# A change to a kernel

A Trainium2 kernel in raw Bass. Each change is traced through the code before it is run; then its result is given, and at the end why.

## The inputs

From the reference program:

~~~python
D_MODEL = 1024
BATCH = 1
SEQ = 1024
DEPTH = 2
DEC_BATCH = 8
DEC_SEQ = 4
PAST_LEN = 8192
PAGE_SIZE = 128
MIX_WIDTH = D_MODEL
MLA_DIM = MIX_WIDTH // 2
RWKV_DIM = MIX_WIDTH // 4
CONV_DIM = MIX_WIDTH - MLA_DIM - RWKV_DIM
MLA_HEADS = 8
MLA_V_DIM = MLA_DIM // MLA_HEADS
MLA_NOPE_DIM = 64
MLA_ROPE_DIM = 32
MLA_Q_RANK = 192
MLA_KV_RANK = 128
ROPE_THETA = 10000.0
ATTN_SCALE = (MLA_NOPE_DIM + MLA_ROPE_DIM) ** -0.5
Q_BLOCK = 128
RWKV_HEAD_DIM = 64
RWKV_HEADS = RWKV_DIM // RWKV_HEAD_DIM
DECAY_LORA = 64
ICLR_LORA = 64
GATE_LORA = 128
GN_EPS = 64e-5
CONV_WIDTH = 3
MLA_PROJ = MLA_Q_RANK + MLA_KV_RANK + MLA_ROPE_DIM
RWKV_PROJ = 3 * RWKV_DIM + DECAY_LORA + ICLR_LORA + GATE_LORA
CONV_PROJ = 3 * CONV_DIM
IN_COLS = MLA_PROJ + RWKV_PROJ + CONV_PROJ
N_GROUPS = 4
EXPERTS_PER_GROUP = 8
N_EXPERTS = N_GROUPS * EXPERTS_PER_GROUP
TOP_K = 2
EXPERT_FF = 256
MOE_BLOCK = 128
ALPHA = (2 * DEPTH) ** 0.25
BETA = (8 * DEPTH) ** -0.25
LN_EPS = 1e-5
RMS_EPS = 1e-6
~~~

The reference program's inputs, by name, type and shape:

~~~text
x_prompt: float32 [1, 1024, 1024]
x_sample: float32 [8, 4, 1024]
cache_ckv: float32 [2, 640, 128, 128]
cache_krope: float32 [2, 640, 128, 32]
state_wkv: float32 [2, 8, 4, 64, 64]
state_shift: float32 [2, 8, 1024]
state_conv: float32 [2, 8, 2, 256]
page_table: int32 [8, 64]
ln_in_g: float32 [1024]
ln_in_b: float32 [1024]
w_in: float32 [2, 1024, 2144]
g_qn: float32 [2, 192]
w_uq: float32 [2, 192, 8, 96]
g_kvn: float32 [2, 128]
w_uk: float32 [2, 128, 8, 64]
w_uv: float32 [2, 128, 8, 64]
mu_shift: float32 [2, 1024]
w0: float32 [2, 256]
w_decay: float32 [2, 64, 256]
a0: float32 [2, 256]
w_iclr: float32 [2, 64, 256]
w_gate_out: float32 [2, 128, 256]
k_k: float32 [2, 256]
k_a: float32 [2, 256]
r_k: float32 [2, 4, 64]
lnx_g: float32 [2, 256]
lnx_b: float32 [2, 256]
conv_w: float32 [2, 3, 256]
w_out: float32 [2, 1024, 1024]
ln1_g: float32 [2, 1024]
ln1_b: float32 [2, 1024]
w_group_router: float32 [2, 1024, 4]
b_group_router: float32 [2, 4]
w_expert_router: float32 [2, 1024, 32]
b_expert_router: float32 [2, 32]
w_exp_gate: float32 [2, 32, 1024, 256]
w_exp_up: float32 [2, 32, 1024, 256]
w_exp_down: float32 [2, 32, 256, 1024]
ln2_g: float32 [2, 1024]
ln2_b: float32 [2, 1024]
~~~

## The kernel

This version passes the check below. Parts that the changes do not touch are left out, as marked.

~~~python
from contextlib import ExitStack
import math
import numpy as np
import concourse.bass as bass
from concourse import mybir
F32 = mybir.dt.float32
I32 = mybir.dt.int32
ACT = mybir.ActivationFunctionType
ALU = mybir.AluOpType
AX = mybir.AxisListType
ds = bass.ds
L, D, P = 2, 1024, 128
SEQ, NB, NT = 1024, 8, 4
NPT = SEQ // P
TILES = NPT + 1
WS = NB * NT
# ... lines 17 to 27 left out
NE, FF, BLK = 32, 256, 64
NBLK = -(-TOK * 2 // BLK) - 1 + NE
NPAIR = NBLK // 2
CAP = NBLK * BLK
A_SLOTS, B_SLOTS = 2, 4
SLOT, SLOT0 = 6144, 0
SKIP = L * NE * P
# ... lines 35 to 46 left out
C_HSEL = C_EYE + 64
C_SEL4 = C_HSEL + 2
C_NEWM = C_SEL4 + 32
C_ROWM = C_NEWM + NB * WS
C_REV = C_ROWM + NB
C_VALID = C_REV + NE
C_PMOD = C_VALID + TILES
C_MH = C_PMOD + 1
C_OWNA, C_OWNB, C_PREVB = (C_MH + 1 + NPAIR * k for k in range(3))
# ... lines 56 to 62 stand in the diff
Q_END = Q_TOK + 2 * TILES
def routing_constants():
    c = np.zeros((P, Q_END), np.float32)
    c[:, Q_COL:Q_COL + P] = np.arange(P) - P
# ... lines 67 to 75 left out
def constants():
    c = np.zeros((P, C_END), np.float32)
# ... lines 78 to 93 left out
    c[:, C_SEL4:C_SEL4 + 32] = r % 32 == np.arange(32)
# ... lines 95 to 101 left out
    c[:, C_REV:C_REV + NE] = NE - np.arange(NE)
# ... lines 103 to 106 left out
    pair = np.arange(NPAIR)
    c[:, C_OWNA:C_OWNA + NPAIR] = SLOT0 + SLOT * (pair % A_SLOTS)
    c[:, C_OWNB:C_OWNB + NPAIR] = SLOT0 + SLOT * (A_SLOTS + pair % B_SLOTS)
    c[:, C_PREVB:C_PREVB + NPAIR] = SLOT0 + SLOT * (A_SLOTS + (pair - 1) % B_SLOTS)
# ... lines 111 to 116 stand in the diff
    freq = (np.float32(10000.0) ** (-np.arange(16, dtype=np.float32) / np.float32(16))).astype(np.float32)
    ang = (pos[:, None] * freq).astype(np.float32).astype(np.float64)
    t = np.zeros((TILES * P, 64), np.float32)
    t[:TOK, 0:16] = t[:TOK, 16:32] = np.cos(ang)
    t[:TOK, 32:48] = -np.sin(ang)
    t[:TOK, 48:64] = np.sin(ang)
    return t.reshape(TILES, P, 64)
# ... lines 124 to 128 left out
        self.sem, self.count, self.made = sem, {}, 0
    def plan(self, stage, steps):
        for s in steps:
            assert (stage, s) not in self.count, (stage, s)
            self.count[stage, s] = len(self.count) + 1
    def at(self, stage, step):
        return self.count[stage, step]
    def mark(self, stage, step):
        self.made += 1
        assert self.count[stage, step] == self.made, (stage, step, self.count[stage, step], self.made)
        return 1
# ... lines 140 to 163 left out
def plan(T):
    heads = range(NH)
    T["dve"].plan("init", ["zero", "idx"])
    for l in range(L + 1):
# ... lines 168 to 223 left out
        for n in range(TILES):
            T["pe"].plan(("out", l, n), ["q0"])
            if n:
                T["pe"].plan(("lg", l, n - 1), ["xT"])
# ... lines 228 to 230 left out
            T["act"].plan(("out", l, n), ["xT", "lg"])
            T["dve"].plan(("out", l, n), ["h0"])
            if n == TILES - 1:
                T["dve"].plan(("route", l), ["E6"])
            T["dve"].plan(("out", l, n), ["h1", "v", "x"])
            T["pool"].plan(("out", l, n), ["rstd"])
        T["pe"].plan(("lg", l, NPT), ["xT", "lg"])
# ... lines 238 to 252 stand in the diff
def build(nc, a, o, scratch):
    with ExitStack() as ctx:
        def sem(name):
            return ctx.enter_context(nc.semaphore(name))
        T = {n: Track(sem(n + "_done")) for n in "pe act dve pool pe_a act_a dve_a pool_a pe_b act_b dve_b pe_s act_s dve_s".split()}
        plan(T)
        pe_m, act_m, dve_m, pool_m, pe_a, act_a, dve_a, pool_a, pe_b, act_b, dve_b, pe_s, act_s, dve_s = T.values()
        three, four = range(3), range(4)
# ... lines 261 to 264 left out
        pd_out, pm_out = [sem(f"pd_out{u}") for u in four], [sem(f"pm_out{u}") for u in range(2)]
        xs_in, cv_in, row_in, rows_out, st_out = (sem(n) for n in ("xs_in", "cv_in", "row_in", "rows_out", "st_out"))
        mixA_out, mixS_out, mixC_out = sem("mixA_out"), sem("mixS_out"), sem("mixC_out")
        ckv_in, kr_in = [sem(f"ckv_in{u}") for u in four], [sem(f"kr_in{u}") for u in range(2)]
        rcst_in, w_out_s, ln1_in, mixT_in, hx_in, x_out = sem("rcst_in"), sem("w_out_s"), sem("ln1_in"), [sem(f"mixT_in{u}") for u in three], [sem(f"hx_in{u}") for u in three], sem("x_out")
        xb_in, yb_out = [sem("xb_in0"), sem("xb_in1")], sem("yb_out")
        guA_in, dnA_in = ([sem(f"{n}A_in{u}") for u in range(A_SLOTS)] for n in ("gu", "dn"))
        guB_in, dnB_in = ([sem(f"{n}B_in{u}") for u in range(B_SLOTS)] for n in ("gu", "dn"))
        def sb(name, shape, dt=F32, scope=ctx):
            return scope.enter_context(nc.sbuf_tensor(name, shape, dt))
        cst = sb("cst", [P, C_END])
        ident, ones = cst[:, C_ID:C_ID + P], cst[:, C_ONES:C_ONES + P]
# ... lines 277 to 279 left out
        gates, m8, den, rden, negm = sb("gates", [P, 2, TILES]), sb("m8", [P, 8]), sb("den", [P, 8]), sb("rden", [P, 8]), sb("negm", [P, 8])
        gn, ss, bon = sb("gn", [P, 16]), sb("ss", [P, 4]), sb("bon", [P, 4])
        smax, snmx, sneg, sden, sdn = sb("smax", [P, 8]), sb("snmx", [32, 8]), sb("sneg", [P, 8]), sb("sden", [P, 8]), sb("sdn", [32, 8])
# ... lines 283 to 289 stand in the diff
        with ExitStack() as s:
            c_a, c_b, c_x, c_h = ([sb(f"c_{n}{u}", [P, D], scope=s) for u in three] for n in "abxh")
            lnr = sb("lnr", [P, 2 * D], scope=s)
            w_in = sb("w_in", [P, 8, COLS], scope=s)
            hTg, hTs = [sb(f"hT{g}", [P, 8, 512], scope=s) for g in range(2)], sb("hTs", [P, 8, WS], scope=s)
# ... lines 295 to 318 left out
        with ExitStack() as s:
            w_out = sb("w_out", [P, 8, D], scope=s)
            o_mixT, o_h = ([sb(f"o_{n}{u}", [P, D], scope=s) for u in three] for n in ("mixT", "h"))
            o_x, o_xT, lnr1 = sb("o_x", [P, D], scope=s), sb("o_xT", [P, D], scope=s), sb("lnr1", [P, 2 * D], scope=s)
            wr, lg = sb("wr", [P, 8, 36], scope=s), sb("lg", [P, TILES, 36], scope=s)
            r_t = [sb(f"r_t{k}", [P, 288], scope=s) for k in range(12)]
            r_pos, r_cnt, r_be = sb("r_pos", [P, 6 * TILES], scope=s), sb("r_cnt", [P, NE, NCB], scope=s), sb("r_be", [64, 64], scope=s)
# ... lines 326 to 335 stand in the diff
        X = [grams[:, 512 * k:512 * k + 512].rearrange("p (h t) -> p h t", h=4) for k in range(10)]
        gD, gDT, gX, gXT, gN, gM, gB, gK, gR, gRT = X
        wukT = grams[0:64, 0:8 * KR]
# ... lines 339 to 356 left out
        ps = ctx.enter_context(nc.psum_tensor("ps", [P, 4096], F32))
        pA, pB, pC, pD = (ps[:, 1024 * k:1024 * k + 1024] for k in range(4))
        bank = [ps[:, 512 * k:512 * k + 512] for k in range(8)]
        K, Q = bank[:4], bank[4:]
# ... lines 361 to 363 left out
        def bc(t, shape):
            return t.unsqueeze(len(shape) - 1).to_broadcast(shape)
# ... lines 366 to 375 left out
        xd, mixd, ybd, pd, pm = (scratch[n] for n in ("xd", "mixd", "ybd", "pd", "pm"))
        block = ctx.enter_context(nc.Block())
        @block.sync
        def _(sp):
# ... lines 380 to 391 left out
            def load_state(l):
                for dst, src in ((vec[:], "vec"), (shp[:].rearrange("p f t -> p (f t)"), "shp"), (cvs[:], "cvs")):
                    sp.dma_start(dst, a[src][l]).then_inc(state_in, 16)
                sp.dma_start(rows[:], a["rows"][l:l + 1].to_broadcast([P, R_END])).then_inc(state_in, 16)
            def load_norm(l):
                if l:
                    sp.wait_ge(act_m.sem, act_m.at(("moe", l - 1), f"dn{NPAIR - 1}"))
                    sp.wait_ge(dve_m.sem, dve_m.at(("moe", l - 1), f"yb{NPAIR - 1}"))
                    sp.wait_ge(yb_out, 16 * NPAIR * l)
                gb = ("ln_in", 0) if l == 0 else ("ln2", l - 1)
                sp.dma_start(lnr[:], a[gb[0]][gb[1]:gb[1] + 1].to_broadcast([P, 2 * D])).then_inc(lnr_in, 16)
# ... lines 403 to 415 left out
            def store_rows_in(l, t):
                W = P if t < NPT else WS
                sp.wait_ge(act_m.sem, act_m.at(("proj", l), f"M{t}"))
# ... lines 419 to 454 left out
            def begin_output(l):
# ... lines 456 to 464 left out
                for k in range(1, 7):
                    sp.dma_start(w_out[:, k, :], a["w_out"][l][:, D * k:D * k + D]).then_inc(w_out_s, 16)
# ... lines 467 to 474 left out
            sp.dma_start(cst[:], a["cst"]).then_inc(consts_in, 16)
            sp.dma_start(flat(pidx), a["pidx"]).then_inc(consts_in, 16)
            for l in range(L):
# ... lines 478 to 518 left out
                for k in (0, 7):
                    sp.dma_start(w_out[:, k, :], a["w_out"][l][:, D * k:D * k + D]).then_inc(w_out_s, 16)
                sp.wait_ge(mixC_out, 16 * TILES * (l + 1))
                sp.wait_ge(pe_b.sem, pe_b.at(("satt", l, NB - 1), "v2"))
                sp.dma_start(lnr1[:], a["ln1"][l:l + 1].to_broadcast([P, 2 * D])).then_inc(ln1_in, 16)
# ... lines 524 to 542 left out
                sp.wait_ge(dve_m.sem, dve_m.at(("route", l), "rows"))
                if l + 1 < L:
                    sp.wait_ge(act_m.sem, act_m.at(("moe", l), "dn8"))
# ... lines 546 to 554 left out
        def _(pool):
            def rsqrt(x, shape):
                mh = cst[:shape[0], C_MH:C_MH + 1]
                return pool.tensor_tensor(x, x, mh.to_broadcast(shape), ALU.pow)
# ... lines 559 to 576 left out
            def pages(l, b, g):
                u = g
                pool.indirect_dma_start(flat(ckvr[u]), None, a["cache_ckv"],
                                        bass.IndirectOffsetOnAxis(ap=pidx[:, l, 4 * b + g:4 * b + g + 1], axis=0)).then_inc(ckv_in[u], 16)
            def ropes(l, b, g):
                pool.indirect_dma_start(krr[g % 2][:], None, a["cache_kr"],
                                        bass.IndirectOffsetOnAxis(ap=pidx[:, l, 4 * b + g:4 * b + g + 1], axis=0)).then_inc(kr_in[g % 2], 16)
# ... lines 584 to 596 left out
                ropes(l, b, 2)
                pool.wait_ge(pe_b.sem, pe_b.at(k, "k4"))
                ropes(l, b, 3)
            def rows_in(l, p):
# ... lines 601 to 611 stand in the diff
                    return
                if p >= B_SLOTS:
                    pool.wait_ge(pe_m.sem, pe_m.at(("moe", l), f"gu{p - B_SLOTS + 1}"))
                fetch(wB[p % B_SLOTS][:, 0:4096], w_gu, rowB, p, guB_in[p % B_SLOTS])
            def guA(l, p):
                if p >= NPAIR:
                    return
                if p >= A_SLOTS:
                    pool.wait_ge(pe_m.sem, pe_m.at(("moe", l), f"gu{p - A_SLOTS}"))
                fetch(wA[p % A_SLOTS][:, 0:4096], w_gu, rowA, p, guA_in[p % A_SLOTS])
            def dnB(l, p):
                if p >= NPAIR:
                    return
                if p >= B_SLOTS:
                    pool.wait_ge(pe_m.sem, pe_m.at(("moe", l), f"dn{p - B_SLOTS + 1}"))
                fetch(wB[p % B_SLOTS][:, 4096:SLOT], w_dn, rowB, p, dnB_in[p % B_SLOTS])
            def dnA(l, p):
                if p >= NPAIR:
                    return
                if p >= A_SLOTS:
                    pool.wait_ge(pe_m.sem, pe_m.at(("moe", l), f"dn{p - A_SLOTS}"))
                fetch(wA[p % A_SLOTS][:, 4096:SLOT], w_dn, rowA, p, dnA_in[p % A_SLOTS])
            def gather(l, t):
                if t >= 3:
                    pool.wait_ge(dve_m.sem, dve_m.at(("norm", l, t - 3), "v"))
                for k, c in enumerate((c_a, c_b)):
                    pool.indirect_dma_start(c[t % 3][:], None, ybd[:], bass.IndirectOffsetOnAxis(ap=dga[:, TILES * k + t:TILES * k + t + 1], axis=0)).then_inc(ya_in[t % 3], 16)
            for t in range(TILES):
                ln_root(("norm", 0, t))
            for l in range(L):
# ... lines 642 to 657 left out
                pool.wait_ge(dve_m.sem, dve_m.at(("route", l), "rows"))
                guB(l, 0)
                guA(l, 0)
                pool.wait_ge(dve_m.sem, dve_m.at(("route", l), "ids"))
# ... lines 662 to 690 left out
        def _(pe):
            def tr(out, in_, w=P):
                s = w if isinstance(w, slice) else slice(0, w)
                return pe.transpose(out, in_, ident[s, s])
            def mm(out, lhsT, rhs, start, stop):
                return pe.matmul(out, lhsT, rhs, start=start, stop=stop, skip_group_check=True)
            def transposed_rows(l, t):
                W = P if t < NPT else WS
                pe.wait_ge(dve_m.sem, dve_m.at(("norm", l, t), "x"))
                if t >= 2:
                    pe.wait_ge(act_m.sem, act_m.at(("proj", l), f"h{t - 2}"))
                elif l:
                    pe.wait_ge(act_m.sem, act_m.at(("moe", l - 1), f"dn{NPAIR - 1}"))
# ... lines 704 to 707 left out
            def feature(l, g, f):
# ... lines 709 to 713 left out
                if f == 0:
                    pe.wait_ge(act_m.sem, act_m.at(("proj", l), f"h{4 * g + 3}"))
# ... lines 716 to 720 left out
            def latent_rows(l, t):
                if t >= 2:
                    pe.wait_ge(act_m.sem, act_m.at(("proj", l), f"M{t - 2}"))
                elif l:
                    pe.wait_ge(dve_m.sem, dve_m.at(("moe", l - 1), f"yb{NPAIR - 1}"))
# ... lines 726 to 732 left out
            def sample_features(l):
                pe.wait_ge(act_m.sem, act_m.at(("proj", l), "h8"))
                pe.wait_ge(act_m.sem, act_m.at(("proj", l), f"F1.{NF - 2}"))
# ... lines 736 to 740 left out
            def sample_features_T(l):
                pe.wait_ge(act_m.sem, act_m.at(("proj", l), "Ft"))
# ... lines 743 to 772 left out
            class Tile:
# ... lines 774 to 905 left out
                def sq(self, r):
# ... lines 907 to 912 left out
                    x, xT = (gD, gDT) if r % 2 == 0 else (gX, gXT)
# ... lines 914 to 916 left out
                def rr(self, r):
# ... lines 918 to 921 left out
                    x, xT = (gX, gXT) if r % 2 == 0 else (gD, gDT)
# ... lines 923 to 1293 left out
            class Output:
# ... lines 1295 to 1318 left out
                def turned(self, n):
                    l = self.l
                    pe.wait_ge(dve_m.sem, dve_m.at(("out", l, n), "x"))
                    if n:
                        pe.wait_ge(act_m.sem, act_m.at(("out", l, n - 1), "lg"))
                    else:
                        pe.wait_ge(act_s.sem, act_s.at(("sfin", l), "a"))
                    for k in range(8):
                        m = tr(K23[:, k * P:k * P + P], o_x[:, k * P:k * P + P])
                    m.then_inc(pe_m.sem, pe_m.mark(("lg", l, n), "xT"))
                def logits(self, n):
                    l = self.l
                    pe.wait_ge(act_m.sem, act_m.at(("out", l, n), "xT"))
# ... lines 1332 to 1336 left out
            def last_slot(l, t):
# ... lines 1338 to 1345 left out
                tr(K[3][0:8, 0:P], smax[:])
                done(tr(K[3][0:8, P:2 * P], sden[:]), "m")
                out.products(4)
                for h in range(NH):
# ... lines 1350 to 1363 left out
                    if h == 0:
                        pe.wait_ge(dve_s.sem, dve_s.at(k, "w"))
                        done(tr(K[3][:, 256:264], sfd[:, 0:P], 8), "wT")
# ... lines 1367 to 1374 left out
                pe.wait_ge(dve_m.sem, dve_m.at(("route", l), "E6"))
                mm(rank[:, 0:7 * NE], cst[:, C_LT:C_LT + P], chosen[:, 0:7 * NE], True, False)
                mm(rank[:, NE:7 * NE], ones, before[:, NE:7 * NE], False, True)
                out.turned(TILES - 1)
                out.logits(TILES - 1)
                pe.wait_ge(dve_m.sem, dve_m.at(("route", l), "E7"))
                mm(rank[:, 8 * NE:9 * NE], cst[:, C_LT:C_LT + P], chosen[:, 8 * NE:9 * NE], True, False)
                mm(rank[:, 8 * NE:9 * NE], ones, before[:, 8 * NE:9 * NE], False, True)
                mm(rank[:, 7 * NE:8 * NE], ones, before[:, 7 * NE:8 * NE], True, False)
                mm(Q[1][:, 64:64 + NE], ones, before[:, 7 * NE:8 * NE], True, False)
                pe.wait_ge(dve_m.sem, dve_m.at(("route", l), "E8"))
                mm(rank[:, 7 * NE:8 * NE], cst[:, C_LT:C_LT + P], chosen[:, 7 * NE:8 * NE], False, True)
                mm(Q[1][:, 64:64 + NE], ones, chosen[:, 7 * NE:8 * NE], False, True).then_inc(pe_m.sem, pe_m.mark(("route", l), "rank"))
                pe.wait_ge(dve_m.sem, dve_m.at(("route", l), "diag"))
                mm(Q[1][:, 0:64], ones[0:64], r_be[:], True, True).then_inc(pe_m.sem, pe_m.mark(("route", l), "be"))
                for c in range(2 * TILES):
                    g = 32 * (c % 4)
                    if c in (0, 8):
                        pe.wait_ge(dve_m.sem, dve_m.at(("route", l), f"oh{c // 8}"))
# ... lines 1394 to 1420 stand in the diff
                    for c in range(2):
                        m = tr(pC[:, c * P:c * P + P], hid[:, c * P:c * P + P])
                    m.then_inc(pe_m.sem, pe_m.mark(k, f"hT{p}"))
                def dn(p, at):
                    pe.wait_ge(act_m.sem, act_m.at(k, f"hT{p}"))
                    if p:
                        pe.wait_ge(act_m.sem, act_m.at(k, f"dn{p - 1}"))
                        pe.wait_ge(dve_m.sem, dve_m.at(k, f"yb{p - 1}"))
                    pe.wait_ge(dnB_in[p % B_SLOTS], 16 * (l * (NPAIR // B_SLOTS) + p // B_SLOTS + 1))
                    pe.wait_ge(dnA_in[p % A_SLOTS], 16 * (l * (NPAIR // A_SLOTS) + p // A_SLOTS + 1))
                    for q in range(2):
                        for c in range(2):
                            w = 4096 + 1024 * c + 512 * q
# ... lines 1434 to 1443 stand in the diff
                    if p + 1 < NPAIR:
                        at = slot_of(p + 1)
# ... lines 1446 to 1453 stand in the diff
                project(l)
                sample_tile(l)
                first_slot(l)
# ... lines 1457 to 1461 left out
        def _(act):
            def cp(out, in_):
                return act.activation(out, in_, ACT.Copy)
            def load_x(l, t):
                src = a["x"] if l == 0 else xd
# ... lines 1467 to 1469 left out
            def scaled(l, t):
                act.wait_ge(x_in[t % 3], 16 * (l * 3 + t // 3 + 1))
                act.activation(c_x[t % 3][:], c_x[t % 3][:], ACT.Copy, scale=ALPHA).then_inc(act_m.sem, act_m.mark(("norm", l, t), "ax"))
# ... lines 1473 to 1477 left out
            def transposed_rows(l, t):
# ... lines 1479 to 1484 left out
                m.then_inc(act_m.sem, act_m.mark(("proj", l), f"h{t}"))
            def conv_feature(l, g, f):
# ... lines 1487 to 1489 left out
                cp(stage[n % 4][:], bank[4 + n % 2]).then_inc(act_m.sem, act_m.mark(("proj", l), f"F{g}.{f}"))
            def latent_rows(l, t):
# ... lines 1492 to 1494 left out
                cp(mst[t % 2][:W], bank[6 + t % 2][:W, 0:MLA]).then_inc(act_m.sem, act_m.mark(("proj", l), f"M{t}"))
            def sample_features(l):
                act.wait_ge(pe_m.sem, pe_m.at(("proj", l), "Ft"))
                act.wait_ge(zero_out, 48)
                for j in four:
                    n = min(512, (NF - 4 * j) * P)
                    m = cp(stage[4][32 * j:32 * j + 32, 0:n], bank[4][32 * j:32 * j + 32, 0:n])
                m.then_inc(act_m.sem, act_m.mark(("proj", l), "Ft"))
            def sample_features_T(l):
# ... lines 1504 to 1509 left out
                cp(cvss[:, 4:6], v3(bank[3], 2, WS)).then_inc(act_m.sem, act_m.mark(("proj", l), "Fs"))
# ... lines 1511 to 1843 left out
            class Output:
                def __init__(self, l):
                    self.l, self.at = l, 0
                def turned(self, n):
                    l, i = self.l, OUT_ORDER[n]
                    act.wait_ge(dve_m.sem, dve_m.at(("out", l, n), "x"))
                    act.dma_start(xd[i * P:i * P + P], o_x[:]).then_inc(x_out, 16)
                    act.wait_ge(pe_m.sem, pe_m.at(("lg", l, n), "xT"))
                    cp(o_xT[:], K23).then_inc(act_m.sem, act_m.mark(("out", l, n), "xT"))
                def logits(self, n):
                    l, i = self.l, OUT_ORDER[n]
                    act.wait_ge(pe_m.sem, pe_m.at(("lg", l, n), "lg"))
                    cp(lg[:, i, :], K[2][:, 0:36]).then_inc(act_m.sem, act_m.mark(("out", l, n), "lg"))
# ... lines 1857 to 1885 left out
            def output(l):
                k = ("route", l)
                act.wait_ge(dve_m.sem, dve_m.at(k, "E8"))
                act.activation(r_g[:, 0:36], r_g[:, 0:36], ACT.Exp).then_inc(act_m.sem, act_m.mark(k, "e1"))
# ... lines 1890 to 1898 stand in the diff
                def hT(p):
                    act.wait_ge(pe_m.sem, pe_m.at(k, f"hT{p}"))
                    cp(hidT[:], pC[:, 0:256]).then_inc(act_m.sem, act_m.mark(k, f"hT{p}"))
                def dn(p):
                    act.wait_ge(pe_m.sem, pe_m.at(k, f"dn{p}"))
                    act.wait_ge(yb_out, 16 * (l * NPAIR + p))
                    cp(yb[:, 512:1024], pD[:, 512:1024]).then_inc(act_m.sem, act_m.mark(k, f"dn{p}"))
                def store(p):
# ... lines 1907 to 1915 stand in the diff
                    hT(p)
                    if p:
# ... lines 1918 to 1925 stand in the diff
                    load_x(l + 1, t)
            for t in three:
                load_x(0, t)
# ... lines 1929 to 1944 left out
        def _(dve):
# ... lines 1946 to 1955 left out
            def normalized(stage, x, out, g):
                u = stage[2] % 2
                dve.wait_ge(pool_m.sem, pool_m.at(stage, "rstd"))
                dve.scalar_tensor_tensor(out[:], x[:], lnt[:, u, 0:1], g[:, 0:D], ALU.subtract, ALU.mult)
                dve.drain()
                dve.scalar_tensor_tensor(out[:], out[:], lnt[:, u, 2:3], g[:, D:2 * D], ALU.mult, ALU.add)\
# ... lines 1962 to 1970 left out
            def norm_v(l, t):
# ... lines 1972 to 1974 left out
                else:
                    dve.wait_ge(ya_in[u], 32 * (3 * (l - 1) + t // 3 + 1))
                    dve.wait_ge(act_m.sem, act_m.at(("norm", l, t), "ax"))
# ... lines 1978 to 1999 left out
            def sample_features(l):
                dve.wait_ge(act_m.sem, act_m.at(("proj", l), "Fs"))
# ... lines 2002 to 2486 left out
            def choose(l, m, n, step=None):
# ... lines 2488 to 2506 left out
                dve.wait_ge(act_m.sem, act_m.at(("out", l, n - 1), "lg"))
# ... lines 2508 to 2538 left out
                if step:
                    done.then_inc(dve_m.sem, dve_m.mark(("route", l), step))
            class Output:
# ... lines 2542 to 2551 left out
                def norm(self, n):
# ... lines 2553 to 2558 left out
                    if n:
                        dve.wait_ge(pe_m.sem, pe_m.at(("lg", l, n - 1), "xT"))
# ... lines 2561 to 2615 left out
            def route(l):
                k_ = ("route", l)
                total = Q[1][:, 64:64 + NE]
                nb, end, first_row = (r_t[10][:, NE * k:NE * k + NE] for k in range(3))
                ended, blk = r_t[8][0:64, 0:NE], r_t[8][0:64, NE:NE + 1]
# ... lines 2621 to 2623 left out
                dve.wait_ge(pe_m.sem, pe_m.at(k_, "rank"))
                tt(r_cnt[:], bc(total, [P, NE, NCB]), rcst[:, Q_BLK:Q_BLK + NCB].unsqueeze(1).to_broadcast([P, NE, NCB]), ALU.is_gt)
# ... lines 2626 to 2628 left out
                dve.tensor_tensor_scan(end, ones[:, 0:NE], nb, 0.0, ALU.mult, ALU.add)
                dve.drain()
                tt(first_row, end, nb, ALU.subtract)
                dve.tensor_scalar(ended, end[0:64], cst[0:64, C_ROW:C_ROW + 1], None, ALU.is_le)
# ... lines 2633 to 2637 left out
                tt(dst, Q[0][:, 0:TILES * NE].rearrange("p (i e) -> p i e", i=TILES), first_row.unsqueeze(1).to_broadcast([P, TILES, NE]), ALU.add)
                dve.tensor_scalar(r_be[:], ident[0:64, 0:64], blk, None, ALU.mult).then_inc(dve_m.sem, dve_m.mark(k_, "diag"))
                dve.drain()
                spots = r_e[:].rearrange("p k (i e) -> p k i e", e=NE)
                tt(spots, spots, dst.unsqueeze(1).to_broadcast([P, 2, TILES, NE]), ALU.mult)
                dve.drain()
                pos, page, col = (r_pos[:, 2 * TILES * k:2 * TILES * k + 2 * TILES] for k in range(3))
                dve.tensor_reduce(pos, r_e[:].rearrange("p k (i e) -> p (k i) e", e=NE), AX.X, ALU.add)
                dve.wait_ge(pe_m.sem, pe_m.at(k_, "be"))
# ... lines 2647 to 2651 left out
                tt(r_page[:], bc(pos, [P, 2 * TILES, NPAIR + 1]), rcst[:, Q_PAIR:Q_PAIR + NPAIR + 1].unsqueeze(1).to_broadcast([P, 2 * TILES, NPAIR + 1]), ALU.is_ge)
# ... lines 2653 to 2655 left out
                dve.tensor_scalar(t_b, eB, float(NE), float(SKIP), ALU.is_ge, ALU.mult)
                dve.scalar_tensor_tensor(t_a, eB, float(P), erow[:].to_broadcast([P, NPAIR]), ALU.mult, ALU.add)
# ... lines 2658 to 2661 left out
                dve.scalar_tensor_tensor(t_c, eA, float(P), erow[:].to_broadcast([P, NPAIR]), ALU.mult, ALU.add)
                dve.drain()
                tt(sameP, own, sameB, ALU.subtract)
                dve.scalar_tensor_tensor(rowA[:], own, float(SKIP), t_c, ALU.mult, ALU.add).then_inc(dve_m.sem, dve_m.mark(k_, "rows"))
# ... lines 2666 to 2669 left out
                for k, (c, e) in enumerate(((0, 8), (8, 2 * TILES))):
                    tt(r_col[:, c:e, :], bc(col[:, c:e], [P, e - c, P]), rcst[:, Q_COL:Q_COL + P].unsqueeze(1).to_broadcast([P, e - c, P]), ALU.is_equal)\
                        .then_inc(dve_m.sem, dve_m.mark(k_, f"oh{k}"))
                dve.tensor_copy(dga[:], pos)
                dve.tensor_scalar(erow[:], erow[:], float(NE * P), None, ALU.add)
                g4 = r_g[:, 0:36].rearrange("p (i g) -> p i g", g=4)
                s0, s1, s2, s3, s4 = (r_g[:, 36 + 9 * k:45 + 9 * k] for k in range(5))
                dve.wait_ge(act_m.sem, act_m.at(k_, "e2"))
# ... lines 2678 to 2681 left out
                dve.drain()
                dve.reciprocal(s2, s0)
                dve.drain()
                tt(gates[:, 0, :], s2, cst[:, C_VALID:C_VALID + TILES], ALU.mult)
# ... lines 2686 to 2692 stand in the diff
                tt(sameB, sameB, cst[:, C_OWNB:C_OWNB + NPAIR], ALU.mult)
                tt(sameP, sameP, cst[:, C_PREVB:C_PREVB + NPAIR], ALU.mult)
                dve.drain()
                tt(own, own, sameB, ALU.add)
# ... lines 2697 to 2703 stand in the diff
                    dve.wait_ge(act_m.sem, act_m.at(k, f"gu{p}"))
                    dve.scalar_tensor_tensor(gt[:], gt[:], 1.0, pB[:, 0:256], ALU.add, ALU.mult)
                    dve.drain()
                    dve.scalar_tensor_tensor(hid[:], gt[:], 0.5, pB[:, 256:512], ALU.mult, ALU.mult).then_inc(dve_m.sem, dve_m.mark(k, step))
                def rows_of(p):
# ... lines 2709 to 2720 stand in the diff
            flat_idx = flat(pidx)
            dve.tensor_scalar(flat_idx, flat_idx, 8.0, None, ALU.mult)
            dve.tensor_copy(erow[:], cst[:, C_ROW:C_ROW + 1])
            dve.drain()
            dve.tensor_scalar(flat_idx, flat_idx, cst[:, C_PMOD:C_PMOD + 1], None, ALU.add).then_inc(dve_m.sem, dve_m.mark("init", "idx"))
            for l in range(L):
# ... lines 2727 to 2732 left out
                route(l)
# ... lines 2734 to 2736 left out
def feature_major(v, f):
    return np.moveaxis(v.reshape(v.shape[:-1] + (f, P)), -1, 0)
def layout(I):
    g = {k: np.asarray(v) for k, v in I.items()}
    A = {}
    x = np.zeros((TILES * P, D), np.float32)
    x[:SEQ], x[SEQ:TOK] = g["x_prompt"][0], g["x_sample"].reshape(WS, D)
    A["x"] = x
    def kmajor(w):
        l, d, n = w.shape
        return w.reshape(l, d // P, P, n).transpose(0, 2, 1, 3).reshape(l, P, -1)
    A["w_in"] = kmajor(g["w_in"])
    A["w_out"] = kmajor(g["w_out"])
    A["wr"] = kmajor(np.concatenate([g["w_group_router"], g["w_expert_router"]], -1))
    uq = g["w_uq"]
    rope = np.zeros((L, 2 * P, 256), np.float32)
    rope[:, :QR] = uq[..., 64:].reshape(L, QR, 256)
    A["wuqr"] = kmajor(rope)
    nope = np.zeros((L, 2 * P, 512), np.float32)
    nope[:, :QR] = uq[..., :64].reshape(L, QR, 512)
    A["wuqn"] = kmajor(nope)
    A["wuk"] = g["w_uk"].reshape(L, KR, 512)
    A["wukT"] = g["w_uk"].transpose(0, 3, 2, 1).reshape(L, 64, NH * KR)
    A["wuv"] = g["w_uv"].reshape(L, KR, 512)
    A["wlora"] = np.concatenate([g["w_decay"], g["w_iclr"]], 1)
    A["wgate"] = g["w_gate_out"]
    parts = [feature_major(g[n].reshape(L, -1), k) for n, k in
             (("mu_shift", 8), ("w0", 2), ("a0", 2), ("k_k", 2), ("k_a", 2), ("r_k", 2))]
    parts += [feature_major(g["conv_w"].reshape(L, 3, 256), 2).reshape(P, L, 6)]
    A["vec"] = np.concatenate(parts, -1).transpose(1, 0, 2)
    A["rows"] = np.concatenate([g[n].reshape(L, -1) for n in ("g_qn", "g_kvn", "lnx_g", "lnx_b", "b_group_router", "b_expert_router")], -1)
    A["ln_in"] = np.concatenate([g["ln_in_g"], g["ln_in_b"]])[None]
    A["ln1"] = np.concatenate([g["ln1_g"], g["ln1_b"]], -1)
    A["ln2"] = np.concatenate([g["ln2_g"], g["ln2_b"]], -1)
    sh = np.zeros((L, P, 8, NB, NT), np.float32)
    sh[..., 0] = g["state_shift"].reshape(L, NB, 8, P).transpose(0, 3, 2, 1)
    A["shp"] = sh.reshape(L, P, -1)
    cv = np.zeros((L, P, 2, NB, 6), np.float32)
# ... lines 2775 to 2781 stand in the diff
    A["cache_kr"] = g["cache_krope"].reshape(L * POOL * 8, KP * RR)
    pages = np.repeat(g["page_table"].reshape(NB * 4, 16), 8, axis=1).T
    A["pidx"] = np.concatenate([pages + l * POOL for l in range(L)], 1)
    A["rcst"] = routing_constants()
    A["cst"], A["window"], A["cs"] = constants(), causal_window(), rope_tables()
    return {k: np.ascontiguousarray(v) for k, v in A.items()}
OUTS = {"y": (TILES * P, D), "ckv": (L * TOK, KR), "kr": (L * TOK, RR), "wkv_p": (L, P, 128), "sh_p": (L, P, 8), "cv_p": (L, P, 2, 2),
        "sh_s": (L, P, 256), "wkv_s": (L, P, 1024), "cv_s": (L, P, 96)}
def kernel(**inputs):
# ... lines 2791 to 2796 left out
    scratch = {n: nc.dram_tensor(n, s, t).ap() for n, s, t in
               (("xd", (TILES * P, D), F32), ("mixd", (TILES, P, D), F32), ("ybd", (CAP, D), F32),
# ... lines 2799 to 2803 left out
    ckv, kr = R["ckv"].reshape(L, TOK, KR), R["kr"].reshape(L, TOK, RR)
    def heads(s):
        s = s.reshape(s.shape[:-3] + (2, 64) + s.shape[-2:])
        s = np.moveaxis(s, (-4, -3, -2, -1), (-3, -1, -4, -2))
        return s.reshape(s.shape[:-4] + (4, 64, 64))
    wkv_p = heads(R["wkv_p"].reshape(L, 1, P, 2, 64))
    wkv_s = heads(R["wkv_s"].reshape(L, P, NB, 2, 64).transpose(0, 2, 1, 3, 4))
    sh_p = R["sh_p"].transpose(0, 2, 1).reshape(L, 1, RW)
    sh_s = R["sh_s"].reshape(L, P, 8, NB, NT)[..., 0].transpose(0, 3, 2, 1).reshape(L, NB, RW)
    cv_p = R["cv_p"].transpose(0, 3, 2, 1).reshape(L, 1, 2, 256)
    cv_s = R["cv_s"].reshape(L, P, 2, NB, 6)[..., 4:6].transpose(0, 3, 4, 2, 1).reshape(L, NB, 2, 256)
    out = (y[:SEQ].reshape(1, SEQ, D), y[SEQ:TOK].reshape(NB, NT, D),
           ckv[:, :SEQ].reshape(L, NPT, P, KR), kr[:, :SEQ].reshape(L, NPT, P, RR), wkv_p, sh_p, cv_p,
           ckv[:, SEQ:].reshape(L, NB, NT, KR), kr[:, SEQ:].reshape(L, NB, NT, RR), wkv_s, sh_s, cv_s)
    return tuple(np.ascontiguousarray(v) for v in out)
~~~

## The check

Each version is built for the chip and then run in the instruction-level simulator with its race detector on. The run must end, and the outputs must be finite and agree with the reference within bounds. A version can fail by a data race, a semaphore race, a deadlock, NaN or inf, wrong values, a read of memory that it has not written, or a refusal by the build. The simulator fills memory that was never written with NaN and refuses most reads of bytes that still belong to an earlier tile.

## Change 1, to the kernel above

~~~diff
--- before.py
+++ after.py
@@ -56,7 +56,8 @@
 C_ROW = C_PREVB + NPAIR
 C_SEG = C_ROW + 1
 C_SEG4 = C_SEG + 2 * P
-C_END = C_SEG4 + WS
+C_QUAD = C_SEG4 + WS
+C_END = C_QUAD + 1
 Q_COL, Q_PAIR, Q_BLK = 0, P, P + NPAIR + 1
 NCB = -(-TOK // BLK)
 Q_TOK = Q_BLK + NCB
@@ -111,6 +112,7 @@
     c[:, C_ROW] = i
     c[:, C_SEG:C_SEG + 2 * P] = np.arange(2 * P) % CH != 0
     c[:, C_SEG4:C_SEG4 + WS] = np.arange(WS) % NT != 0
+    c[:, C_QUAD] = i // 32
     return c
 def rope_tables():
     pos = np.concatenate([np.arange(SEQ), 8192 + np.arange(WS) % NT]).astype(np.float32)
@@ -238,15 +240,13 @@
         T["pe"].plan(("route", l), ["rank", "be", "part", "ids"])
         T["act"].plan(("route", l), ["e1", "e2"])
         T["dve"].plan(("route", l), ["E7", "E8", "diag", "rows", "oh0", "oh1", "part", "ids"])
-        T["pe"].plan(("moe", l), ["xT0", "gu0", "xT1"])
-        T["act"].plan(("moe", l), ["xT0", "gu0", "xT1"])
-        T["dve"].plan(("moe", l), ["hid0"])
+        T["pe"].plan(("moe", l), ["gu0"])
+        T["act"].plan(("moe", l), ["gu0"])
+        T["dve"].plan(("moe", l), ["xT0", "xT1", "hid0", "xT2"])
         for p in range(NPAIR):
-            T["pe"].plan(("moe", l), ([f"dn{p - 1}"] if p else []) + [f"hT{p}"] + ([f"gu{p + 1}"] if p + 1 < NPAIR else []) +
-                         ([f"xT{p + 2}"] if p + 2 < NPAIR else []))
-            T["act"].plan(("moe", l), ([f"dn{p - 1}"] if p else []) + [f"hT{p}"] + ([f"gu{p + 1}"] if p + 1 < NPAIR else []) +
-                          ([f"xT{p + 2}"] if p + 2 < NPAIR else []))
-            T["dve"].plan(("moe", l), ([f"yb{p - 1}"] if p else []) + ([f"hid{p + 1}"] if p + 1 < NPAIR else []))
+            T["pe"].plan(("moe", l), ([f"dn{p - 1}"] if p else []) + [f"hT{p}"] + ([f"gu{p + 1}"] if p + 1 < NPAIR else []))
+            T["act"].plan(("moe", l), ([f"dn{p - 1}"] if p else []) + [f"hT{p}"] + ([f"gu{p + 1}"] if p + 1 < NPAIR else []))
+            T["dve"].plan(("moe", l), ([f"yb{p - 1}"] if p else []) + ([f"hid{p + 1}"] if p + 1 < NPAIR else []) + ([f"xT{p + 3}"] if p + 3 < NPAIR else []))
         T["pe"].plan(("moe", l), [f"dn{NPAIR - 1}"])
         T["act"].plan(("moe", l), [f"dn{NPAIR - 1}"])
         T["dve"].plan(("moe", l), [f"yb{NPAIR - 1}"])
@@ -283,7 +283,7 @@
         smg = sb("smg", [P, 4])
         pidx = sb("pidx", [P, 2, 32], I32)
         dga = sb("dga", [P, 2 * TILES], I32)
-        idall = sb("idall", [P, NPAIR], I32)
+        idall = sb("idall", [P, 4 * NPAIR], I32)
         rowA, rowB, offA = sb("rowA", [P, NPAIR], I32), sb("rowB", [P, NPAIR], I32), sb("offA", [1, NPAIR], I32)
         erow = sb("erow", [P, 1])
         bns, lnt = sb("bns", [P, 2, 12]), sb("lnt", [P, 2, 4])
@@ -326,10 +326,10 @@
             r_page, r_col = sb("r_page", [P, 2 * TILES, NPAIR + 1], scope=s), sb("r_col", [P, 2 * TILES, P], scope=s)
             r_own, rcst = sb("r_own", [P, 2 * TILES, NPAIR], scope=s), sb("rcst", [P, Q_END], scope=s)
             r_e, r_sum = sb("r_e", [P, 2, TILES * NE], scope=s), sb("r_sum", [P, TILES, NE], scope=s)
-            r_part, r_g = sb("r_part", [P, P], scope=s), sb("r_g", [P, 36 + 5 * TILES], scope=s)
+            r_part, r_g = sb("r_part", [P, 4 * P], scope=s), sb("r_g", [P, 36 + 5 * TILES], scope=s)
         with ExitStack() as s:
             xb = [sb(f"xb{k}", [P, D], scope=s) for k in range(2)]
-            xbT, yb = sb("xbT", [P, D], scope=s), sb("yb", [P, D], scope=s)
+            xbT, yb = [sb(f"xbT{k}", [P, D], scope=s) for k in range(2)], sb("yb", [P, D], scope=s)
             gt, hid, hidT = (sb(n, [P, 256], scope=s) for n in ("gt", "hid", "hidT"))
             w_slots = sb("w_slots", [P, (A_SLOTS + B_SLOTS) * SLOT], scope=s)
         wA, wB = ([w_slots[:, SLOT * k:SLOT * k + SLOT] for k in r] for r in (range(A_SLOTS), range(A_SLOTS, A_SLOTS + B_SLOTS)))
@@ -601,11 +601,13 @@
                 if p >= NPAIR:
                     return
                 if p >= 2:
-                    pool.wait_ge(pe_m.sem, pe_m.at(("moe", l), f"xT{p - 2}"))
-                pool.indirect_dma_start(xb[p % 2][:], None, xd[:], bass.IndirectOffsetOnAxis(ap=idall[:, p:p + 1], axis=0)).then_inc(xb_in[p % 2], 16)
+                    pool.wait_ge(dve_m.sem, dve_m.at(("moe", l), f"xT{p - 2}"))
+                for q in four:
+                    pool.indirect_dma_start(xb[p % 2][:, 256 * q:256 * q + 256], None, x_quarters, bass.IndirectOffsetOnAxis(ap=idall[:, 32 * q + p:32 * q + p + 1], axis=0)).then_inc(xb_in[p % 2], 16)
             def fetch(dst, src, row, p, in_):
                 pool.indirect_dma_start(dst, None, src, bass.IndirectOffsetOnAxis(ap=row[:, p:p + 1], axis=0),
                                         bounds_check=SKIP - 1, oob_is_err=False).then_inc(in_, 16)
+            x_quarters = xd.rearrange("t (r c) -> (t r) c", r=4)
             w_gu, w_dn = (a[w].rearrange("e p n -> (e p) n") for w in ("w_gu", "w_dn"))
             def guB(l, p):
                 if p >= NPAIR:
@@ -1394,27 +1396,21 @@
                     m = mm(Q[2][g:g + 32, 0:P], r_own[:, c, :], r_col[:, c, :], c < 4, c >= 2 * TILES - 4)
                 m.then_inc(pe_m.sem, pe_m.mark(("route", l), "part"))
                 pe.wait_ge(dve_m.sem, dve_m.at(("route", l), "part"))
-                mm(Q[3][:, 0:NPAIR], r_part[:], cst[:, C_SEL4:C_SEL4 + 32], True, True).then_inc(pe_m.sem, pe_m.mark(("route", l), "ids"))
+                for q in four:
+                    m = mm(Q[3][:, 32 * q:32 * q + NPAIR], r_part[:, P * q:P * q + P], cst[:, C_SEL4:C_SEL4 + 32], True, True)
+                m.then_inc(pe_m.sem, pe_m.mark(("route", l), "ids"))
             def experts(l):
                 k = ("moe", l)
-                def xT(p):
-                    pe.wait_ge(xb_in[p % 2], 16 * (l * (NPAIR // 2) + p // 2 + 1))
-                    if p:
-                        pe.wait_ge(act_m.sem, act_m.at(k, f"xT{p - 1}"))
-                    else:
-                        pe.wait_ge(dve_m.sem, dve_m.at(("route", l), "ids"))
-                    for c in range(8):
-                        m = tr(pA[:, c * P:c * P + P], xb[p % 2][:, c * P:c * P + P])
-                    m.then_inc(pe_m.sem, pe_m.mark(k, f"xT{p}"))
                 def slot_of(p):
                     return pe.value_load(offA[0:1, p:p + 1], min_val=0, max_val=(A_SLOTS + B_SLOTS - 1) * SLOT)
                 def gu(p, at):
-                    pe.wait_ge(act_m.sem, act_m.at(k, f"xT{p}"))
+                    pe.wait_ge(dve_m.sem, dve_m.at(k, f"xT{p}"))
                     pe.wait_ge(guB_in[p % B_SLOTS], 16 * (l * (NPAIR // B_SLOTS) + p // B_SLOTS + 1))
                     pe.wait_ge(guA_in[p % A_SLOTS], 16 * (l * (NPAIR // A_SLOTS) + p // A_SLOTS + 1))
+                    x = xbT[p % 2]
                     for c in range(8):
-                        mm(pB[64:128, 0:512], xbT[:, c * P + 64:c * P + P], wB[p % B_SLOTS][:, 512 * c:512 * c + 512], c == 0, c == 7)
-                        m = mm(pB[0:64, 0:512], xbT[:, c * P:c * P + 64], w_slots[:, ds(at + 512 * c, 512)], c == 0, c == 7)
+                        mm(pB[64:128, 0:512], x[:, c * P + 64:c * P + P], wB[p % B_SLOTS][:, 512 * c:512 * c + 512], c == 0, c == 7)
+                        m = mm(pB[0:64, 0:512], x[:, c * P:c * P + 64], w_slots[:, ds(at + 512 * c, 512)], c == 0, c == 7)
                     m.then_inc(pe_m.sem, pe_m.mark(k, f"gu{p}"))
                 def hT(p):
                     pe.wait_ge(dve_m.sem, dve_m.at(k, f"hid{p}"))
@@ -1434,10 +1430,8 @@
                             mm(pD[64:128, 512 * q:512 * q + 512], hidT[:, c * P + 64:c * P + P], wB[p % B_SLOTS][:, w:w + 512], c == 0, c == 1)
                             m = mm(pD[0:64, 512 * q:512 * q + 512], hidT[:, c * P:c * P + 64], w_slots[:, ds(at + w, 512)], c == 0, c == 1)
                     m.then_inc(pe_m.sem, pe_m.mark(k, f"dn{p}"))
-                xT(0)
                 at = slot_of(0)
                 gu(0, at)
-                xT(1)
                 for p in range(NPAIR):
                     if p:
                         dn(p - 1, slot_of(p - 1))
@@ -1446,8 +1440,6 @@
                     hT(p)
                     if p + 1 < NPAIR:
                         gu(p + 1, at)
-                    if p + 2 < NPAIR:
-                        xT(p + 2)
                 dn(NPAIR - 1, slot_of(NPAIR - 1))
             pe.wait_ge(consts_in, 32)
             for l in range(L):
@@ -1890,9 +1882,6 @@
                 act.activation(r_g[:, 72:81], r_g[:, 72:81], ACT.Exp).then_inc(act_m.sem, act_m.mark(k, "e2"))
             def experts(l):
                 k = ("moe", l)
-                def xT(p):
-                    act.wait_ge(pe_m.sem, pe_m.at(k, f"xT{p}"))
-                    cp(xbT[:], pA).then_inc(act_m.sem, act_m.mark(k, f"xT{p}"))
                 def gu(p):
                     act.wait_ge(pe_m.sem, pe_m.at(k, f"gu{p}"))
                     act.activation(gt[:], pB[:, 0:256], ACT.Tanh, scale=0.5).then_inc(act_m.sem, act_m.mark(k, f"gu{p}"))
@@ -1907,9 +1896,7 @@
                     act.wait_ge(dve_m.sem, dve_m.at(k, f"yb{p}"))
                     act.wait_ge(act_m.sem, act_m.at(k, f"dn{p}"))
                     act.dma_start(ybd[p * P:p * P + P], yb[:]).then_inc(yb_out, 16)
-                xT(0)
                 gu(0)
-                xT(1)
                 for p in range(NPAIR):
                     if p:
                         dn(p - 1)
@@ -1918,8 +1905,6 @@
                         store(p - 1)
                     if p + 1 < NPAIR:
                         gu(p + 1)
-                    if p + 2 < NPAIR:
-                        xT(p + 2)
                 dn(NPAIR - 1)
                 store(NPAIR - 1)
                 for t in three:
@@ -2686,7 +2671,7 @@
                 dve.drain()
                 tt(gates[:, 1, :], gates[:, 0, :], s4, ALU.mult)
                 dve.wait_ge(pe_m.sem, pe_m.at(k_, "part"))
-                dve.tensor_copy(r_part[:], Q[2][:, 0:P]).then_inc(dve_m.sem, dve_m.mark(k_, "part"))
+                dve.tensor_copy(r_part[:].rearrange("p (q r t) -> p q r t", q=4, r=4), Q[2][:, 0:P].rearrange("p (q t) -> p q t", q=4).unsqueeze(2).to_broadcast([P, 4, 4, 32])).then_inc(dve_m.sem, dve_m.mark(k_, "part"))
                 dve.tensor_scalar(own, own, -1.0, 1.0, ALU.mult, ALU.add)
                 dve.drain()
                 tt(own, own, cst[:, C_OWNA:C_OWNA + NPAIR], ALU.mult)
@@ -2697,7 +2682,7 @@
                 dve.drain()
                 tt(offA[:], own[0:1], sameP[0:1], ALU.add)
                 dve.wait_ge(pe_m.sem, pe_m.at(k_, "ids"))
-                dve.tensor_copy(idall[:], Q[3][:, 0:NPAIR]).then_inc(dve_m.sem, dve_m.mark(k_, "ids"))
+                dve.tensor_scalar(idall[:], Q[3][:, 0:4 * NPAIR], 4.0, cst[:, C_QUAD:C_QUAD + 1], ALU.mult, ALU.add).then_inc(dve_m.sem, dve_m.mark(k_, "ids"))
             def experts(l):
                 k = ("moe", l)
                 def hidden(p, step):
@@ -2709,12 +2694,22 @@
                     dve.wait_ge(pe_m.sem, pe_m.at(k, f"dn{p}"))
                     dve.wait_ge(yb_out, 16 * (l * NPAIR + p))
                     dve.tensor_copy(yb[:, 0:512], pD[:, 0:512]).then_inc(dve_m.sem, dve_m.mark(k, f"yb{p}"))
+                def xT(p):
+                    dve.wait_ge(xb_in[p % 2], 64 * (l * (NPAIR // 2) + p // 2 + 1))
+                    if p >= 2:
+                        dve.wait_ge(pe_m.sem, pe_m.at(k, f"gu{p - 2}"))
+                    dve.transpose(xbT[p % 2][:].rearrange("p (c i t) -> p i c t", c=8, i=4), xb[p % 2][:].rearrange("p (i c t) -> p i c t", c=8, i=4)).then_inc(dve_m.sem, dve_m.mark(k, f"xT{p}"))
+                xT(0)
+                xT(1)
                 hidden(0, "hid0")
+                xT(2)
                 for p in range(NPAIR):
                     if p:
                         rows_of(p - 1)
                     if p + 1 < NPAIR:
                         hidden(p + 1, f"hid{p + 1}")
+                    if p + 3 < NPAIR:
+                        xT(p + 3)
                 rows_of(NPAIR - 1)
             dve.memset(stage[4][:], 0.0).then_inc(dve_m.sem, dve_m.mark("init", "zero"))
             dve.wait_ge(consts_in, 32)
@@ -2775,7 +2770,7 @@
     cv[..., 0:2] = g["state_conv"].reshape(L, NB, 2, 2, P).transpose(0, 4, 3, 1, 2)
     A["cvs"] = cv.reshape(L, P, -1)
     A["stS"] = g["state_wkv"].reshape(L, NB, 2, 2, 64, 64).transpose(0, 3, 5, 1, 2, 4).reshape(L, P, -1)
-    A["w_gu"] = np.concatenate([w.reshape(L * NE, 8, P, FF).transpose(0, 2, 1, 3) for w in
+    A["w_gu"] = np.concatenate([w.reshape(L * NE, 4, 8, 32, FF).transpose(0, 1, 3, 2, 4).reshape(L * NE, P, 8, FF) for w in
                                 (g["w_exp_gate"], g["w_exp_up"])], -1).reshape(L * NE, P, 4096)
     A["w_dn"] = g["w_exp_down"].reshape(L * NE, 2, P, D).transpose(0, 2, 1, 3).reshape(L * NE, P, 2048)
     A["cache_ckv"] = g["cache_ckv"].reshape(L * POOL * 8, KP * KR)
~~~

### Trace

1. Hunks in order.
 - Constants: one column `C_QUAD` = partition // 32.
 - `plan`: PE and ACT lose every `xT{p}`. DVE gains `xT0, xT1` before `hid0` and `xT2` after it, then `xT{p+3}` after `hid{p+1}`.
 - Buffers: `idall` goes from 32 to 128 columns, `r_part` from 128 to 512, and `xbT` becomes two tiles, moving `w_slots` up by 4096 bytes.
 - Pool `rows_in`: four quarter gathers per pair, into `xb[p % 2]`, each +16 on `xb_in[p % 2]`.
 - PE: four ids matmuls into `Q[3]` (bank 7); `xT` is removed with its waits; `gu` waits for DVE.
 - ACT: the `xT` copy out of `pA` is removed.
 - DVE: the `r_part` copy broadcasts, the `idall` copy becomes a `tensor_scalar`, and `xT` transposes.
 - Host: `w_gu` rows are permuted.

2. Sizes. TOK = 1056, so NBLK = 33 - 1 + 32 = 64, NPAIR = 32, and `4 * NPAIR` = 128, which agrees with columns 32q..32q+31 for q = 0..3. `C_QUAD` is one column before the new `C_END`, and `constants()` fills it for all 128 partitions.

3. Do the index values suit the quarter gathers? The broadcast copy gives r_part[k, 128q + 32r + t] = Q[2][k, 32q + t]. Matmul q then gives Q[3][m, 32q + n] = the sum over k % 32 == n of Q[2][k, 32q + m % 32], the id of token 32q + m % 32 in pair n. `tensor_scalar` makes it 4·id + m // 32. `xd` has 1152 rows, so `x_quarters` has 4608 rows of 256 columns; the values are small and exact in fp32. Partition 32a + b, column block q receives token 32q + b, feature quarter a. This closes.

4. Are four `start=True` matmuls in bank 7 harmful? By the Trainium skill's PSUM page, `first_mm` clears the has_written bits of the bank, not its data. Each matmul here is a complete group on its own 32 columns, so nothing accumulates afterwards. `m.then_inc` sits on the last one, and the skill's TensorE page has matmuls completing in program order. Closed.

5. Does the transpose match the weights? Each 32×32 block gives xbT[32a + s, 128c + 32i + b] = xb[32a + b, 256i + 32c + s] = feature 256a + 32c + s of token 32i + b. The host reshape `4, 8, 32, FF` followed by `(0, 1, 3, 2, 4)` puts feature 256a + 32c + s at partition 32a + s, chunk c. They match. The operands are fp32, in SBUF, start at partition 0 and have three free dims with runs of 32. The VectorE page gives 32×32 blocks as the DVE's form; its fp32 support is not stated there.

6. DVE order. The code runs xT0, xT1, hid0, xT2, then for p = 0: hid1, xT3; for p = 1: yb0, hid2, xT4; for p = 28: yb27, hid29, xT31; for p = 29..31 no xT; then yb31. The plan lists the same. PE is gu0, then hT0, gu1, dn0, hT1 and so on; ACT agrees.

7. Does `xb_in` count correctly? Four gathers give 64 per pair; slot 0 sees 16 pairs per layer. xT0 in layer 0 waits for 64, xT2 for 128, xT30 for 1024, and layer 1's xT0 for 64·17 = 1088. Could pair 2's increments mix with pair 0's? `rows_in(p)` waits for DVE `xT{p - 2}`, which follows the full count for pair p - 2. No mixture occurs.

8. Reuse of `xbT`. `xT(p)` waits for PE `gu{p - 2}` before overwriting slot p % 2. xT0 and xT1 of layer 1 have no such wait, but DVE has already passed layer 0's `dn31`, later than `gu31` on PE. Is there a cycle? xT3 needs gu1, which needs xT1 and weights; gu1 is issued after hT0, which needs hid0. It needs nothing from xT3. Middle trip: xT15 needs gu13, and hid13 had already waited for ACT gu13. Free of deadlock on the printed lines.

9. Does the shifted `w_slots` meet live route data? `guB(l, 0)` writes after `"rows"`, before `"ids"`. Counted from a common scope base, slot B0's gate part now covers bytes 72704 to 89088, formerly 68608 to 84992. In the output scope `r_t[8]` starts near 85392 and `r_t[10]` ends near 88848. So tiles 8 to 10 and the start of 11 now lie under the early fetch. DVE still reads `own`, `sameB` and `sameP` after `"rows"`; their definitions are left out, so a second race is possible here but not proved.

10. Waits lost with the removed PE `xT`. Its first trip did `pe.wait_ge(dve_m.sem, dve_m.at(("route", l), "ids"))`. Previously `xT(0)` stood before `at = slot_of(0)`. What else did that wait protect? `slot_of(0)` is `pe.value_load(offA[0:1, 0:1], ...)`. The writer is DVE: `tt(offA[:], own[0:1], sameP[0:1], ALU.add)`, issued after the `"part"` mark and before the `"ids"` mark.

11. Is `slot_of(0)` ordered after that write by anything else? PE's last DVE wait is now `("route", l), "part"`, then the four ids matmuls, then `experts(l)`: `at = slot_of(0)` and only afterwards `gu(0, at)` with its wait on DVE `xT0`. On DVE the sequence after `"part"` is own·(-1)+1, a drain, further products and adds with drains, then `offA`. None of these signals PE before `"ids"`. `sample_tile` and `first_slot` run on PE after `experts` in program order or in an earlier layer, and give nothing newer for this layer. The `gu` wait is one instruction too late.

12. Following it in layer 0: PE is released at `"part"` and needs no further event to load offA[0]. DVE still has a chain of operations before writing that word. The load therefore tends to come first and takes a value nobody wrote; in layer 1 it takes layer 0's offset or collides with the new write. Later loads, `slot_of(1)` onward, follow `gu(0)`'s wait on `xT0`, which is beyond `"ids"` on DVE, and are safe.

13. Weighing. The unordered pair `value_load(offA)` on PE against `tt(offA[:], ...)` on DVE exists on every schedule, in both layers, and is the firm fault. Its label could also be a read of unwritten memory if the load itself is refused in layer 0, or a wrong slot address afterwards. With the race detector on, the likeliest report is the unordered access to `offA`. The possible overlap in step 9 would carry the same class. The forecast is a data race.

Verdict before the run: it fails with a data race (chance of passing: 4 in 100).

### Result

The version read memory that it had not written, or went out of bounds.

~~~text
RuntimeError: Attempt to read data for sbuf tensor offA (id: 35) accessed memory that's uninitialized
~~~

## Trying a fix

Steps 10 to 12 found it: the uninitialized `offA` (id 35) is the word loaded by `slot_of(0)`. PE needs the `"ids"` wait before that load. Step 9's likely overlap is closed too: allocating `xbT1` after `w_slots` restores the old base of `w_slots`.

~~~diff
--- before.py
+++ after.py
@@ -330,7 +330,8 @@
         with ExitStack() as s:
             xb = [sb(f"xb{k}", [P, D], scope=s) for k in range(2)]
-            xbT, yb = [sb(f"xbT{k}", [P, D], scope=s) for k in range(2)], sb("yb", [P, D], scope=s)
+            xbT, yb = [sb("xbT0", [P, D], scope=s)], sb("yb", [P, D], scope=s)
             gt, hid, hidT = (sb(n, [P, 256], scope=s) for n in ("gt", "hid", "hidT"))
             w_slots = sb("w_slots", [P, (A_SLOTS + B_SLOTS) * SLOT], scope=s)
+            xbT.append(sb("xbT1", [P, D], scope=s))
         wA, wB = ([w_slots[:, SLOT * k:SLOT * k + SLOT] for k in r] for r in (range(A_SLOTS), range(A_SLOTS, A_SLOTS + B_SLOTS)))
         X = [grams[:, 512 * k:512 * k + 512].rearrange("p (h t) -> p h t", h=4) for k in range(10)]
@@ -1431,4 +1432,5 @@
                             m = mm(pD[0:64, 512 * q:512 * q + 512], hidT[:, c * P:c * P + 64], w_slots[:, ds(at + w, 512)], c == 0, c == 1)
                     m.then_inc(pe_m.sem, pe_m.mark(k, f"dn{p}"))
+                pe.wait_ge(dve_m.sem, dve_m.at(("route", l), "ids"))
                 at = slot_of(0)
                 gu(0, at)
~~~

The wait puts the load after the write of `offA`; DVE reaches `"ids"` from PE's own ids matmuls, so no cycle forms. The semaphore plan and space total stay unchanged. With `w_slots` back at its old base, the early fetch covers the same bytes as in the passing kernel. The risks left are live data of left-out lines under `xbT1` and the simulator's fp32 block transpose with its four-dimensional views. A pass is likely. Chance of passing: 82 in 100.

The patched version passed the check.

The run confirms the patch as a whole, not on a chip. The wait cures the fault and gives up no part of the change. Moving `xbT1` adds no order, but no run tested it alone, and the overlap that it avoids rests on left-out lines. "restores the old base of `w_slots`" holds only relative to the scope's base: the wider `idall` still shifts the absolute address.

## Why change 1 failed

The rule is the check's own: memory not yet written may as a rule not be read. In the passing kernel the deleted `xT(0)` carried the protecting wait, ahead of the first register load. Restoring it is a cure, because the `"ids"` mark follows the write on DVE's FIFO queue.

A chip could be harmed too (not run). The Trainium skill's overview says engines synchronize only through semaphores, so the load can return leftover bytes, or layer 0's offset in layer 1, and the matmuls of `gu(0, at)` that take `w_slots` at `at` could then read weights at a wrong offset; `dn(0, ...)` loads its offset anew, after the wait on `xT0`.

The trace in hindsight. Step 13 went wrong: it chose "a data race" because the pair is unordered, assuming the race detector would speak first. Step 12 had already written that the load "takes a value nobody wrote". In layer 0 only four matmuls stand before the load, against several drained DVE operations before the write, so the read was likely to be refused before the write came. The printed code and the check's rule pointed that way.

Step 11 also misplaces two calls: `sample_tile(l)` and `first_slot(l)` are printed right after `project(l)`, at the head of the layer's work, not after `experts`. The conclusion stands, because neither can signal a later `offA` write.

Step 9's byte figures recount correctly. The failing run stopped at the load, and the patched version no longer places the early fetch over tiles 8 to 10, so neither run shows whether that overlap was a fault.

To carry over. When a change deletes a block on one engine, list every wait in it and find each later read that relied on it, including register loads such as `value_load`. If the unordered read, such as this register load, is likely to run before the buffer's first write, expect an uninitialized read ahead of a race report.
